# A change to a kernel

A Trainium2 kernel in raw Bass. Each change is traced through the code before it is run; then its result is given, and at the end why.

## The inputs

From the reference program:

~~~python
D_MODEL = 1024
BATCH = 1
SEQ = 512
DEPTH = 4
N_MIXERS = 3
N_HEADS = 16
HEAD_DIM = 64
Q_DIM = N_HEADS * HEAD_DIM
N_KV_HEADS = 4
GQA_GROUP = N_HEADS // N_KV_HEADS
WINDOW = 128
BLOCK = 128
GMLP_WIDTH = D_MODEL
GMLP_CHUNK = 128
GMLP_GROUPS = 8
GMLP_GROUP_DIM = GMLP_WIDTH // GMLP_GROUPS
KV_RANK = 128
IDX_HEADS = 8
IDX_DIM = 64
TOPK_MAX = 256
REL_BUCKETS = 32
REL_MAX_DIST = 128
D_FF = 2816
CONV_WIDTH = 3
EPS = 1e-6
SWA_IN = (N_HEADS + 2 * N_KV_HEADS) * HEAD_DIM
DSA_SPLITS = (Q_DIM, Q_DIM + KV_RANK, Q_DIM + KV_RANK + IDX_HEADS * IDX_DIM, Q_DIM + KV_RANK + IDX_HEADS * IDX_DIM + IDX_DIM)
DSA_IN = DSA_SPLITS[3] + IDX_HEADS
kernel_name = 'hybrid_swa_gmlp_dsa_convffn'
~~~

The reference program's inputs, by name, type and shape:

~~~text
x: float32 [1, 512, 1024]
rel_bias: float32 [32, 16]
l0_norm_pre_mix: float32 [1024]
l0_norm_post_mix: float32 [1024]
l0_attn_w_in: float32 [1024, 1536]
l0_attn_sinks: float32 [16]
l0_attn_w_out: float32 [1024, 1024]
l0_norm_pre_ffn: float32 [1024]
l0_norm_post_ffn: float32 [1024]
l0_ffn_w_up: float32 [1024, 5632]
l0_ffn_conv_w: float32 [3, 5632]
l0_ffn_conv_b: float32 [5632]
l0_ffn_w_down: float32 [2816, 1024]
l1_norm_pre_mix: float32 [1024]
l1_norm_post_mix: float32 [1024]
l1_gmlp_w_in: float32 [1024, 2048]
l1_gmlp_ln_g: float32 [1024]
l1_gmlp_ln_b: float32 [1024]
l1_gmlp_w_s: float32 [8, 128, 128]
l1_gmlp_b_s: float32 [8, 128]
l1_gmlp_w_out: float32 [1024, 1024]
l1_norm_pre_ffn: float32 [1024]
l1_norm_post_ffn: float32 [1024]
l1_ffn_w_up: float32 [1024, 5632]
l1_ffn_conv_w: float32 [3, 5632]
l1_ffn_conv_b: float32 [5632]
l1_ffn_w_down: float32 [2816, 1024]
l2_norm_pre_mix: float32 [1024]
l2_norm_post_mix: float32 [1024]
l2_dsa_w_in: float32 [1024, 1736]
l2_dsa_kv_norm: float32 [128]
l2_dsa_kidx_norm: float32 [64]
l2_dsa_w_uk: float32 [128, 16, 64]
l2_dsa_w_uv: float32 [128, 16, 64]
l2_dsa_w_out: float32 [1024, 1024]
l2_norm_pre_ffn: float32 [1024]
l2_norm_post_ffn: float32 [1024]
l2_ffn_w_up: float32 [1024, 5632]
l2_ffn_conv_w: float32 [3, 5632]
l2_ffn_conv_b: float32 [5632]
l2_ffn_w_down: float32 [2816, 1024]
l3_norm_pre_mix: float32 [1024]
l3_norm_post_mix: float32 [1024]
l3_attn_w_in: float32 [1024, 1536]
l3_attn_sinks: float32 [16]
l3_attn_w_out: float32 [1024, 1024]
l3_norm_pre_ffn: float32 [1024]
l3_norm_post_ffn: float32 [1024]
l3_ffn_w_up: float32 [1024, 5632]
l3_ffn_conv_w: float32 [3, 5632]
l3_ffn_conv_b: float32 [5632]
l3_ffn_w_down: float32 [2816, 1024]
~~~

## The kernel

This version passes the check below. Parts that the changes do not touch are left out, as marked.

~~~python
import math
from contextlib import ExitStack
import numpy as np
import concourse.bass as bass
from concourse import mybir
P = 128
D = 1024
SEQ = 512
DEPTH = 4
KT = D // P
TT = SEQ // P
HEADS = 16
HD = 64
KV_HEADS = 4
PAIRS = HEADS // 2
# ... lines 16 to 34 left out
DOUBLES = UNITS // 2
# ... lines 36 to 41 left out
    at = np.arange(REV)
# ... lines 43 to 52 left out
def build(nc, slabs, x_in, gains, conv, sinks, rel_bias, onehot, wsT, ln_g, ln_b, b_s, kv_g, kidx_g, out):
# ... lines 54 to 59 left out
    with ExitStack() as ctx:
        def sb(name, shape, dt=f32):
            return ctx.enter_context(nc.sbuf_tensor(name, shape, dt))
        def sem(name):
            return ctx.enter_context(nc.semaphore(name))
# ... lines 65 to 75 left out
        vbuf = sb("vbuf", [P, TT, D])
# ... lines 77 to 87 left out
        kidx_gain = sb("kidx_gain", [P, HD])
# ... lines 89 to 102 left out
        ps = ctx.enter_context(nc.psum_tensor("ps", [P, 8, SEQ], f32))
# ... lines 104 to 144 left out
        q_ev = sem("q_ev")
# ... lines 146 to 158 left out
        sw_exp = sem("sw_exp")
        sw_recip = sem("sw_recip")
        sw_norm = sem("sw_norm")
        sw_pT = sem("sw_pT")
        sw_pT_ev = sem("sw_pT_ev")
# ... lines 164 to 169 stand in the diff
        bn2 = sem("bn2")
        bn_ms = sem("bn_ms")
        bn_rt = sem("bn_rt")
        bn_r = sem("bn_r")
        ln1 = sem("ln1")
# ... lines 175 to 201 left out
        K_AT, Q_AT, QI_AT, SC_AT, KI_AT = 8, 16, 0, 4, 7
# ... lines 203 to 215 left out
        for L, (b, kind) in enumerate(zip(BASE, KINDS)):
# ... lines 217 to 231 left out
        def weight_pair(part, n):
            if early(n):
                b = max(b for b in EARLY_TILES if b <= n)
                start = SEQ * EARLY_TILES[b][(n - b) // 2] + 2 * D * part
                return flat_act_r[:, start:start + 2 * D].rearrange("p (s d) -> p s d", s=2)
            return (w_hi, w_lo)[part][:, n % RING:n % RING + 2, :]
        def weight(part, c):
            if early(c):
                n = max(b for b in EARLY_TILES if b <= c)
                return weight_pair(part, c - (c - n) % 2)[:, (c - n) % 2, :]
            return (w_hi, w_lo)[part][:, c % RING, :]
# ... lines 243 to 248 left out
        def toks(t):
            return slice(t * P, (t + 1) * P)
# ... lines 251 to 261 left out
        def at_places(flat, start, d, i):
            first, second = ((t + 1) * P for t in at_tiles(d))
            start, w = (start, first) if i == 0 else (start + 2 * first, second)
            return flat[:, start:start + 2 * w].rearrange("p (e c) -> p e c", e=2)
        def at_scored(d, i):
            return at_places(flat_act, AT_SET * (d % 3), d, i)
        def at_probs_T(d, i):
            return at_places(flat_work, AT_SET * (d % 3), d, i)
        IDX_STEPS = (TT - 1) * IDX_HEADS // 2
        IDX_FILL = {1: ((4, 2, 6),), 3: ((4, 6, 8), (5, 0, 2)), 5: ((5, 2, 4),), 8: ((5, 4, 8),)}
# ... lines 272 to 278 stand in the diff
        def tiles_of(d):
            return 2 * (d % 2), 2 * (d % 2) + 1
        def width(b):
            return len(window(b)) * P
        def sw_pair(d):
# ... lines 284 to 287 left out
        def sw_own(d):
            start = 16 * (P + 1) + SEQ * (d % 3)
            return flat_work[:, start:start + SEQ].rearrange("p (b e c) -> p b e c", b=2, e=2)
        def sw_previous(d):
            return vbuf[:, d % 3, SEQ // 2:SEQ // 2 + SEQ].rearrange("p (b e c) -> p b e c", b=2, e=2)
# ... lines 293 to 298 stand in the diff
            return h_hi[:, c - 2, :], h_lo[:, c - 2, :]
        block = ctx.enter_context(nc.Block())
        @block.sync
        def _(sp):
            def load_x(t):
# ... lines 304 to 314 left out
            def ring_slabs(first, end):
                loops = (end - first) // RAW
                with sp.Fori(0, loops) as i:
                    for r in range(RAW):
                        ring(first + r, i)
                for c in range(first + RAW * loops, end):
# ... lines 321 to 327 left out
            for L, kind in enumerate(KINDS):
# ... lines 329 to 360 left out
        def _(pool):
# ... lines 362 to 376 left out
            def swa_probs(L):
                s, a = ATT[L] // 2, ATT[L]
                D0 = DOUBLES * s
# ... lines 380 to 383 left out
                def part(d):
                    first = 1 if d % 2 == 0 else 0
                    own, previous = (places[:, first:2, :, :].rearrange("p b e c -> p (b e) c")
                                     for places in (sw_own(d), sw_previous(d)))
                    pool.wait_ge(sw_pT_ev, D0 + d + 1)
                    if d >= 3:
                        pool.wait_ge(sw_values, D0 + d - 2)
                    pool.affine_select(out=previous, in_=own, compare_op=ALU.is_gt, fill=0.0, base=0,
                                       pattern=[[0, 2 * (2 - first)], [-1, P]], channel_multiplier=1).then_inc(sw_parted, 1)
                    pool.affine_select(out=own, in_=own, compare_op=ALU.is_ge, fill=0.0, base=0,
                                       pattern=[[0, 2 * (2 - first)], [1, P]], channel_multiplier=-1).then_inc(sw_parted, 1)
                pool.wait_ge(nsink_made, 1)
                pool.wait_ge(q_ev, PAIRS * a + 1)
                def normalise(d):
                    b = tiles_of(d)[0]
                    pool.wait_ge(sw_recip, D0 + d + 1)
                    probs = sw_pair(d)[:, :, :, 0:P]
                    pool.tensor_tensor(probs, probs, rden[:, b:b + 2, :].unsqueeze(3).to_broadcast([P, 2, 2, P]), ALU.mult)\
# ... lines 402 to 413 left out
            def at_probs(n):
                for d in range(DOUBLES):
                    pool.wait_ge(at_recip, d + 1)
                    for i, b in enumerate(at_tiles(d)):
                        j, probs = 2 * (d % 2) + i, at_scored(d, i)
# ... lines 419 to 449 left out
        def _(sc):
            squares = [0]
            def split_hi(c, i=0):
# ... lines 453 to 457 left out
                sc.activation(w_hi[:, c % RING, :], raw[:, c % RAW, :], ACT.Copy).then_inc(hi_made, 1)
            def split_early(c):
                n = max(b for b in EARLY_TILES if b <= c)
                sc.wait_ge(early_in[c - n], 16 * passed(n))
                sc.activation(weight(0, c), early_raw[:, c - n, :], ACT.Copy).then_inc(early_hi, 1)
# ... lines 463 to 480 left out
            def norms(k, n):
                post, pre = k > 0, k < 2 * DEPTH
                def root(places, source, column, done):
# ... lines 484 to 488 left out
                    sc.activation(rt[:, column:column + 1], ss[:, column:column + 1], ACT.Sqrt,
                                  bias=eps[:, 0:1], scale=1.0 / D).then_inc(done, 1)
# ... lines 491 to 502 left out
                def hi(t):
                    sc.wait_ge(xn_T, TT * k + t + 1)
                    sc.activation(h_hi[:, :, toks(t)], ps[:, 2 * t:2 * t + 2, :].rearrange(
                        "p a (k t) -> p (a k) t", t=P), ACT.Copy).then_inc(h_hi_made, 1)
# ... lines 507 to 509 left out
                def last_tile():
                    t = TT - 1
                    for half in range(2):
# ... lines 513 to 517 left out
                        sc.activation(work[:, 1, half * SEQ:(half + 1) * SEQ], ps[:, 2 * t + half, :], ACT.Square,
                                      accum_out=ss[:, t + 4 * half:t + 4 * half + 1]).then_inc(squared, 1)
# ... lines 520 to 522 left out
                    sc.activation(rt[:, t:t + 1], ss[:, t + 4:t + 5], ACT.Sqrt, bias=ms[:, t:t + 1], scale=1.0 / D)\
# ... lines 524 to 529 left out
                elif pre:
# ... lines 531 to 534 left out
                for stage, number in order:
                    stage(number)
                    if k == 0 and stage is split_hi and number == n:
                        sc.wait_ge(rows_mm, 1)
                        sc.activation(flat_act[0:HEADS, D:D + 2 * REV].rearrange("p (t c) -> p t c", t=2),
                                      ps[0:HEADS, 6:8, 0:REV], ACT.Copy).then_inc(rows_sb, 1)
# ... lines 541 to 547 left out
            def down(n0, tiles, ready, r0, parts=0, first=False):
                def a_part(c, i=0):
                    sc.wait_ge(ready, 4 * i + (r0 + c + 1))
                    if c < tiles - 4 and not (isinstance(i, int) and 4 * i + c < 2):
                        sc.wait_ge(w_used, 4 * i + (n0 + c - 1))
                    sc.wait_ge(consts_in, 16 * EXTRA)
                    sc.activation(input_places(c, tiles)[0], act[:, 4 * i + c, :], ACT.Copy).then_inc(a_hi_made, 1)
                if first:
                    a_part(0)
                    a_part(1)
                    return
                loops = (tiles - 5) // 4
                if loops:
                    with sc.Fori(0, loops) as i:
                        for j in range(4):
                            a_part(j + 2, i)
                            split_hi(n0 + j + AHEAD, i)
                for c in range(4 * loops, tiles - 6):
                    a_part(c + 2)
                    split_hi(n0 + c + AHEAD)
                for c in range(tiles - 4, tiles):
                    a_part(c)
# ... lines 570 to 577 left out
            def attention(L):
                n, a = BASE[L], ATT[L]
                nw = n + IN_SLABS[2]
                def evac_pT(d):
# ... lines 582 to 587 left out
                    sc.activation(at_probs_T(d, 0), ps[:, 4:6, 0:w], ACT.Copy).then_inc(at_pT_ev[0], 1)
                def exps(d):
                    for i in range(2):
                        j, scored = 2 * (d % 2) + i, at_scored(d, i)
                        sc.wait_ge(at_added, 2 * d + i + 1)
                        for e in range(2):
                            last = sc.activation(scored[:, e, :], scored[:, e, :], ACT.Exp, bias=negm[:, j, e:e + 1],
                                                 scale=-1.0, accum_out=den[:, j, e:e + 1])
                    last.then_inc(at_exp, 1)
                def a_part(c):
                    sc.wait_ge(at_o_ev, 2 * c + 2)
                    if c == 2:
                        sc.wait_ge(w_used, nw)
                    sc.activation(sw_outputs(c)[0], act[:, Q_AT + c, :], ACT.Copy).then_inc(a_hi_made, 1)
                for d in range(DOUBLES + AT_VALUES_LAG + 1):
                    if AT_LAG < d < DOUBLES + AT_LAG:
                        evac_pT(d - AT_LAG)
                    if d in AT_A_HI:
                        a_part(AT_A_HI[d])
                    if d < DOUBLES:
                        exps(d)
                    if d == 1:
                        sc.wait_ge(w_used, nw)
                        sc.activation(act[:, Q_AT + PAIRS - 1, :], ps[:, 7, :], ACT.Copy, scale=HD ** -0.5).then_inc(q_ev, 1)
# ... lines 612 to 617 left out
                for c in range(4):
                    split_hi(nw + c + AHEAD)
                root_table()
            def swa_mix(L):
                n, s = BASE[L], ATT[L] // 2
# ... lines 623 to 629 stand in the diff
                        sc.wait_ge(sw_values, D0 + d - 2)
                    sc.activation(sw_own(d), ps[:, SW_PT, :].rearrange("p (b e c) -> p b e c", b=2, e=2), ACT.Copy)\
                      .then_inc(sw_pT_ev, 1)
                def exps(d):
                    sc.wait_ge(sw_sink, D0 + d + 1)
                    for i, b in enumerate(tiles_of(d)):
                        sc.wait_ge(sw_added, 2 * (D0 + d) + i + 1)
                        for e in range(2):
                            places = sw_scored(d, i)[:, e, :]
                            last = sc.activation(places, places, ACT.Exp, bias=negm[:, b, e:e + 1], scale=-1.0,
                                                 accum_out=den[:, b, e:e + 1])
                    last.then_inc(sw_exp, 1)
                def a_part(c):
                    sc.wait_ge(sw_o_ev, PAIRS * s + c + 1)
# ... lines 644 to 657 stand in the diff
                    for d in (2 * m, 2 * m + 1):
# ... lines 659 to 667 stand in the diff
                a_part(6)
                evac_pT(DOUBLES - 1)
                a_part(7)
                for j in range(EARLY):
                    split_early(nw + OUT_SLABS + j)
# ... lines 673 to 675 left out
            def gmlp_in(L):
                n = BASE[L]
                for p in range(4):
                    sc.wait_ge(w_used, n + 2 * p + 2)
                    b = 2 * (p % 2)
                    sc.activation(vbuf[:, :, 256 * p:256 * p + 256],
# ... lines 682 to 685 left out
                for g in range(GROUPS):
# ... lines 687 to 692 left out
                    if g == GROUPS - 2:
                        down(n + IN_SLABS[1], OUT_SLABS, mix_u, 0, first=True)
            def dsa_in(L):
# ... lines 696 to 702 left out
                for t in range(TT):
                    last = sc.activation(work[:, 1, SEQ + HD * t:SEQ + HD * t + HD], pin[:, t, P:P + HD], ACT.Square,
# ... lines 705 to 708 left out
                def evac_qi(m):
                    sc.wait_ge(w_used, n + 2 + m + 1)
                    sc.activation(act[:, QI_AT + m, :], ps[:, 2 + m, :], ACT.Copy).then_inc(qi_ev, 1)
# ... lines 712 to 720 left out
                for i in range(IDX_STEPS):
                    if i == 2:
                        sc.wait_ge(ix_T, 2)
                        sc.activation(a_hi[:, 0, :], ps[:, 6, :], ACT.Copy).then_inc(c_hi_made, 1)
# ... lines 725 to 731 left out
                def evac_q(m, used):
                    sc.wait_ge(w_used, used)
                    sc.activation(act[:, Q_AT + m, :], ps[:, 4 + m % 4, :], ACT.Copy, scale=HD ** -0.5).then_inc(q_ev, 1)
                    split_hi(used - 1 + AHEAD)
                evac_q(0, n + 7)
                for o in range(16):
# ... lines 738 to 741 left out
                    dst = act[:, K_AT + o, :] if o < 8 else vbuf[:, (o - 8) // 2, (o % 2) * SEQ:(o % 2 + 1) * SEQ]
                    sc.activation(dst, ps[:, o % 4, :], ACT.Copy).then_inc(kvp_ev, 1)
                    if o % 8 == 7:
                        split_hi(n + 7 + o // 8 + AHEAD)
                for m in range(1, PAIRS - 1):
                    evac_q(m, n + 9 + m)
            def ffn_up(L, n0):
                def pair(c, i=0):
                    par = c % 2
                    n = 4 * i + (n0 + 2 * c)
                    for e in range(2):
# ... lines 753 to 757 left out
                        sc.activation(work[:, par, e * SEQ:(e + 1) * SEQ], ps[:, 2 * par + e, :], ACT.Identity,
                                      bias=conv_sb[:, L, t, 3:4], scale=conv_sb[:, L, t, 2:3]).then_inc(tap2, 1)
# ... lines 760 to 808 left out
        def _(ve):
# ... lines 810 to 822 left out
            def norms(k, n):
# ... lines 824 to 837 left out
                def add(t):
                    ve.wait_ge(post_y, p0 + t + 1)
                    ve.tensor_tensor(x[:, t, :], x[:, t, :], work[:, 0, :], ALU.add).then_inc(x_new, 1)
# ... lines 841 to 852 left out
                def last_tile():
                    t = TT - 1
                    ve.wait_ge(squared, SQUARES + 1)
                    ve.tensor_scalar(ms[:, t:t + 1], ss[:, t:t + 1], 1.0 / D, EPS, ALU.mult, ALU.add).then_inc(tail_ms, 1)
                    ve.wait_ge(x_new, p0 + t)
                    for half in range(2):
                        ve.wait_ge(squared, SQUARES + 1 + half)
                        cols = slice(half * SEQ, (half + 1) * SEQ)
                        ve.tensor_tensor(work[:, 0, cols], ps[:, 2 * t + half, :], g_post[:, cols], ALU.mult).then_inc(tail_z, 1)
# ... lines 862 to 864 left out
                    for half in range(2):
                        ve.wait_ge(tail_z, half + 1)
                        cols = slice(half * SEQ, (half + 1) * SEQ)
                        ve.scalar_tensor_tensor(x[:, t, cols], work[:, 0, cols], rinv[:, t:t + 1], x[:, t, cols],
                                                ALU.mult, ALU.add).then_inc(x_new, 1)
# ... lines 870 to 881 left out
            def down(n0, tiles, a0, first=False):
                def a_part(c, i=0):
                    hi, lo = input_places(c, tiles)
                    ve.wait_ge(a_hi_made, 4 * i + (a0 + c + 1))
                    ve.tensor_tensor(lo, act[:, 4 * i + c, :], hi.bitcast(f32), ALU.subtract).then_inc(a_made, 1)
# ... lines 887 to 907 left out
            def attention(L):
                n, a = BASE[L], ATT[L]
                nw = n + IN_SLABS[2]
                def scored(d, i):
# ... lines 912 to 917 left out
                    if tail:
                        for e in range(2):
                            h = 2 * m + e
                            ve.tensor_tensor_reduce(
                                places[:, e, 0:tail], ps[:, 2 * i + e, 0:tail], bias[:, h, 0:1].to_broadcast([P, tail]),
                                scale=-1.0, scalar=3.0e38, op0=ALU.add, op1=ALU.min,
                                accum_out=mx[:, j, e:e + 1]).then_inc(at_tail, 1)
                    for e in range(2):
# ... lines 926 to 928 left out
                        last = ve.tensor_tensor_reduce(
                            places[:, e, tail:w], ps[:, 2 * i + e, tail:w], bias[:, h, near - (w - tail):near],
                            scale=-1.0, scalar=mx[:, j, e:e + 1] if tail else 3.0e38, op0=ALU.add, op1=ALU.min,
# ... lines 932 to 946 left out
                def evac_o(d):
                    tiles = slice(0, TT, 3) if d % 2 == 0 else slice(1, 3)
                    ve.wait_ge(at_values, d + 1)
                    ve.tensor_copy(act[:, Q_AT + d // 2, :].rearrange("p (t c) -> p t c", c=P)[:, tiles, :],
                                   ps[:, AT_OUT, :].rearrange("p (t c) -> p t c", c=P)[:, tiles, :]).then_inc(at_o_ev, 1)
                def a_part(c):
                    hi, lo = sw_outputs(c)
                    ve.wait_ge(a_hi_made, 30 * L + c + 1)
                    ve.tensor_tensor(lo, act[:, Q_AT + c, :], hi.bitcast(f32), ALU.subtract).then_inc(a_made, 1)
                ve.wait_ge(bias_ready, BIAS_READY[a])
                ve.wait_ge(mask_made, TT - 1)
                for d in range(DOUBLES + AT_VALUES_LAG + 2):
# ... lines 959 to 970 left out
                    if AT_VALUES_LAG <= d < DOUBLES + AT_VALUES_LAG:
                        evac_o(d - AT_VALUES_LAG)
                    if d in AT_A_LO:
                        a_part(AT_A_LO[d])
# ... lines 975 to 978 left out
            def swa_mix(L):
                n, a = BASE[L], ATT[L]
                s, nq, nw = a // 2, n + 4, n + 12
                D0 = DOUBLES * s
                def scored(d):
                    first = 1 if d % 2 == 0 else 0
                    ve.wait_ge(sw_scores, D0 + d + 1)
                    both = sw_scores_of(d)[:, :, 2 * P * first:].rearrange("p e (b w c) -> p e b w c", w=2, c=P)
                    ve.copy_predicated(both[:, :, :, 0, :],
                                       keep_cur.unsqueeze(1).unsqueeze(1).to_broadcast([P, 2, 2 - first, P]),
                                       both[:, :, :, 1, :]).then_inc(sw_merged, 1)
                    if d >= 4:
                        ve.wait_ge(sw_pT, D0 + d - 3)
                    for i, b in enumerate(tiles_of(d)):
                        if i == first:
                            ve.wait_ge(sw_merged, D0 + d + 1)
                        for e in range(2):
                            h = 2 * (d // 2) + e
                            last = ve.tensor_tensor_reduce(
                                sw_scored(d, i)[:, e, 0:P], sw_scores_of(d)[:, e, 2 * P * i:2 * P * i + P],
                                bias[:, h, P:2 * P] if b == 0 else bias[:, h, 0:P],
                                scale=-1.0, scalar=nsink[:, s, h:h + 1], op0=ALU.add, op1=ALU.min,
                                accum_out=negm[:, b, e:e + 1])
                        last.then_inc(sw_added, 1)
                def recip(d):
                    b = tiles_of(d)[0]
                    ve.wait_ge(sw_exp, D0 + d + 1)
                    if d >= 2:
                        ve.wait_ge(sw_norm, D0 + d - 1)
# ... lines 1008 to 1014 stand in the diff
                    ve.tensor_tensor(lo, act[:, c, :], hi.bitcast(f32), ALU.subtract).then_inc(a_made, 1)
                for g in range(2):
                    ve.wait_ge(w_used, n + g + 1)
                    for e in range(2):
                        for half in range(2):
                            last = ve.tensor_copy(act[HD * half:HD * half + HD, K_AT + 2 * g + e, :],
                                                  ps[HD * e:HD * e + HD, g, :])
                    split_lo(n + g + AHEAD)
                ve.wait_ge(w_used, n + 4)
                ve.tensor_copy(vbuf[:, :, 0:256], ps[:, 2:4, :].rearrange("p a (t c) -> p (a t) c", c=256))\
# ... lines 1025 to 1027 left out
                    ve.tensor_scalar(nsink[:, :, :], sink_sb[:, :, :], -1.0, None, ALU.mult).then_inc(nsink_made, 1)
                split_lo(n + 2 + AHEAD)
                split_lo(n + 3 + AHEAD)
                split_lo(nq + AHEAD)
                ve.wait_ge(nsink_made, 1)
# ... lines 1033 to 1038 stand in the diff
                        a_part(3)
                    scored(2 * m + 1)
                    recip(2 * m)
                    if m in (2, 3):
                        a_part(m - 2)
# ... lines 1044 to 1051 stand in the diff
                evac_o(PAIRS - 1)
                a_part(7)
                for j in range(EARLY):
                    split_early(nw + OUT_SLABS + j)
                for c in range(4):
                    split_lo(nw + c + AHEAD)
            def gmlp_in(L):
# ... lines 1059 to 1063 left out
                for t in range(TT):
                    for q in range(2):
                        last = ve.bn_stats(bnst[:, t, q, :], vbuf[:, t, q * SEQ:(q + 1) * SEQ])
# ... lines 1067 to 1072 left out
                ve.tensor_scalar(ms[:, 8:8 + TT], bnag[:, :, 1], 1.0, EPS, ALU.mult, ALU.add).then_inc(bn_ms, 1)
# ... lines 1074 to 1076 left out
                for t in range(TT):
                    ve.tensor_scalar(vbuf[:, t, :], vbuf[:, t, :], bnag[:, t, 0:1], rinv[:, 8 + t:9 + t],
# ... lines 1079 to 1082 left out
                for t in range(TT):
                    ve.wait_ge(ln1, t + 1)
                    ve.tensor_tensor(two(vbuf[:, t, :]), two(vbuf[:, t, :]), LNG, ALU.mult).then_inc(ln2, 1)
                split_lo(n + 10 + AHEAD)
                for t in range(TT):
                    ve.wait_ge(ln2, t + 1)
                    ve.tensor_tensor(two(vbuf[:, t, :]), two(vbuf[:, t, :]), LNB, ALU.add).then_inc(ln_done, 1)
                split_lo(n + 11 + AHEAD)
                for g in range(GROUPS):
                    tmp = work[:, 0, SEQ * (g % 2):SEQ * (g % 2) + SEQ]
                    ve.wait_ge(mix_done, g + 1)
                    ve.tensor_tensor(tmp.rearrange("p (n t) -> p n t", t=P),
                                     ps[:, 4 + g % 4, :].rearrange("p (n t) -> p n t", t=P),
                                     BS[:, g:g + 1, :].to_broadcast([P, TT, P]), ALU.add).then_inc(mix_b, 1)
# ... lines 1097 to 1101 left out
                    if g == 6:
                        down(n + IN_SLABS[1], OUT_SLABS, 30 * L, first=True)
                split_lo(n + 14 + AHEAD)
                split_lo(n + 15 + AHEAD)
            def dsa_in(L):
# ... lines 1107 to 1109 left out
                kn = work[:, 0, SEQ:D].rearrange("p (t e c) -> p t e c", e=2, c=HD)
# ... lines 1111 to 1113 left out
                ve.tensor_scalar(ms[:, 8:12], ss[:, 8:12], 1.0 / P, EPS, ALU.mult, ALU.add)
                ve.tensor_scalar(ms[:, 12:16], ss[:, 12:16], 1.0 / HD, EPS, ALU.mult, ALU.add).then_inc(ix_ms, 1)
                ve.tensor_scalar(wi[:, :, :], pin[:, :, P + HD:P + HD + IDX_HEADS],
                                 IDX_HEADS ** -0.5 * HD ** -0.5, None, ALU.mult)
# ... lines 1118 to 1120 left out
                for t in range(TT):
                    last = ve.scalar_tensor_tensor(
                        kn[:, t, :, :], pin[:, t, P:P + HD].unsqueeze(1).to_broadcast([P, 2, HD]), rinv[:, 12 + t:13 + t],
                        kidx_gain[:, :].unsqueeze(1).to_broadcast([P, 2, HD]), ALU.mult, ALU.mult)
# ... lines 1125 to 1131 left out
                for i in range(IDX_STEPS):
# ... lines 1133 to 1139 left out
                    for e in range(2):
# ... lines 1141 to 1144 left out
                        else:
                            ve.wait_ge(isc_sum, r if e else r - 2 * (TT - 1) + 2)
                            ve.scalar_tensor_tensor(score, relu, wi[:, b, h:h + 1], score, ALU.mult, ALU.add)\
# ... lines 1148 to 1164 left out
            def ffn_up(L, n0):
                def pair(c, i=0):
                    par = c % 2
                    u0 = 4 * i + (UP_SLABS * L + 2 * c)
                    for tap, done, before, sh in ((1, tap1, tap2, 1), (0, tap0, tap1, 2)):
                        for e in range(2):
# ... lines 1171 to 1173 left out
                            ve.scalar_tensor_tensor(y, ps[:, 2 * par + e, 0:SEQ - sh], conv_sb[:, L, t, tap:tap + 1], y,
                                                    ALU.mult, ALU.add).then_inc(done, 1)
# ... lines 1176 to 1207 left out
        def _(pe):
            def forward(c, i, bank, part=range(KT)):
                s = c % RING
                if part[0] == 0:
                    pe.wait_ge(lo_made, 4 * i + made(c))
                for k in part:
                    hi, lo = w_hi[:, s, k * P:(k + 1) * P], w_lo[:, s, k * P:(k + 1) * P]
                    pe.matmul(ps[:, bank, :], hi, h_hi[:, k, :], start=k == 0, stop=False)
                    pe.matmul(ps[:, bank, :], hi, h_lo[:, k, :], start=False, stop=False)
                    last = pe.matmul(ps[:, bank, :], lo, h_hi[:, k, :], start=False, stop=k == KT - 1)
                if part[-1] == KT - 1:
                    last.then_inc(w_used, 1)
# ... lines 1220 to 1263 left out
            def down(n0, tiles, a0, free, k):
# ... lines 1265 to 1276 left out
                def tile(c, i=0):
                    arrived(c, i)
                    first = isinstance(i, int) and c + 4 * i == 0
# ... lines 1280 to 1313 left out
            def norms_and(k, n, kinds):
                def part(g, half):
# ... lines 1316 to 1369 left out
            def attention(L, k):
                n, a = BASE[L], ATT[L]
                nw = n + IN_SLABS[2]
                def scores(d):
                    m = d // 2
                    pe.wait_ge(q_ev, PAIRS * a + m + 1)
# ... lines 1376 to 1386 left out
                    for i, b in enumerate(at_tiles(d)):
                        w = (b + 1) * P
                        for e in range(2):
                            rows = slice(HD * e, HD * e + HD)
                            last = pe.matmul(ps[:, 2 * i + e, 0:w], act[rows, Q_AT + m, toks(b)], act[rows, K_AT + m, 0:w],
                                             start=b == 0, stop=True)
                        last.then_inc(at_scores, 1)
                def transposes_of(d):
                    for i, b in enumerate(at_tiles(d)):
                        w = (b + 1) * P
                        if d == 0 and i == 1:
                            pe.wait_ge(q_ev, PAIRS * (a + 1))
# ... lines 1399 to 1406 left out
                def values(d):
                    if d >= 1:
                        pe.wait_ge(at_o_ev, d)
                    for i, b in enumerate(at_tiles(d)):
                        pe.wait_ge(at_pT_ev[i], d + 1)
                        for t in range(b + 1):
                            for e in range(2):
                                h = 2 * (d // 2) + e
                                last = pe.matmul(ps[HD * e:HD * e + HD, AT_OUT, toks(b)], vbuf[:, t, HD * h:HD * h + HD],
                                                 at_probs_T(d, i)[:, e, toks(t)], start=t == 0, stop=t == b)
                    last.then_inc(at_values, 1)
                for d in range(DOUBLES + AT_VALUES_LAG):
                    if AT_LAG <= d < DOUBLES + AT_LAG:
                        transposes_of(d - AT_LAG)
                    if d == 0:
                        pe.wait_ge(q_ev, PAIRS * a + 4)
                    if d in AT_LAST_QUERY:
                        forward(n + 15, 0, 7, AT_LAST_QUERY[d])
# ... lines 1425 to 1442 left out
            def swa_mix(L, k):
                n, a = BASE[L], ATT[L]
                s, nq, nw = a // 2, n + 4, n + 12
                D0 = DOUBLES * s
                def scores(d):
# ... lines 1448 to 1450 left out
                    if d % 2 == 0:
                        pe.wait_ge(q_ev, PAIRS * a + m + 1)
                    if d >= 2:
                        pe.wait_ge(sw_added, 2 * (D0 + d - 1))
                    for i, b in enumerate(tiles_of(d)):
                        t0, w = window(b)[0], width(b)
                        for half in range(2):
                            start, end = (HD if b and half else 0), (w if half else w - HD)
                            queries_of = slice(b * P + HD * half, b * P + HD * half + HD)
                            for e in range(2):
                                rows = slice(HD * e, HD * e + HD)
                                last = pe.matmul(
                                    sw_scores_of(d)[HD * half:HD * half + HD, e, 2 * P * i + start:2 * P * i + end],
                                    act[rows, Q_AT + m, queries_of],
                                    act[rows, K_AT + m // 2, t0 * P + start:t0 * P + end], start=True, stop=True)
                    last.then_inc(sw_scores, 1)
                def transposes_of(d):
                    pe.wait_ge(sw_norm, D0 + d + 1)
                    if d >= 1:
                        pe.wait_ge(sw_pT_ev, D0 + d)
                    for i, b in enumerate(tiles_of(d)):
                        for e in range(2):
                            last = pe.transpose(ps[:, SW_PT, (2 * i + e) * P:(2 * i + e + 1) * P],
                                                sw_scored(d, i)[:, e, 0:P], ident[:, :])
                    last.then_inc(sw_pT, 1)
                def values(m):
                    g = m // 2
                    if m >= 1:
                        pe.wait_ge(sw_o_ev, PAIRS * s + m)
                    for d in (2 * m, 2 * m + 1):
                        pe.wait_ge(sw_parted, 2 * (D0 + d + 1))
                        for i, b in enumerate(tiles_of(d)):
                            for t in window(b):
                                probs = sw_own(d) if t == b else sw_previous(d)
                                for e in range(2):
                                    last = pe.matmul(ps[HD * e:HD * e + HD, SW_OUT, toks(b)],
# ... lines 1487 to 1500 stand in the diff
                queries(1, begin)
                for m in range(PAIRS):
                    scores(2 * m)
                    scores(2 * m + 1)
                    if m >= 1:
                        transposes_of(2 * m - 2)
                        if m == 1:
                            queries(2, second)
                        elif m + 1 < PAIRS:
# ... lines 1510 to 1515 stand in the diff
                    if m == 0:
                        queries(1, rest)
                        queries(2, begin)
                    elif m == 1:
                        queries(2, last)
                    elif m + 1 < PAIRS:
                        queries(m + 1, rest)
                    else:
# ... lines 1524 to 1530 stand in the diff
                block_of(0, 0)
                block_of(1, 0)
                transposes_of(DOUBLES - 1)
                block_of(2, 0)
                block_of(3, 0)
                block_of(0, 1)
                block_of(1, 1)
                values(PAIRS - 1)
# ... lines 1539 to 1541 left out
                pe.wait_ge(sw_o_ev, PAIRS * (s + 1))
# ... lines 1543 to 1545 left out
            def gmlp_in(L):
                n = BASE[L]
                def mix(g):
# ... lines 1549 to 1552 left out
                    for c in range(TT):
                        last = pe.matmul(ps[:, 4 + g % 4, toks(c)], vbuf[:, c, g * P:(g + 1) * P], WS[:, g, :],
# ... lines 1555 to 1559 left out
                for g in range(GROUPS):
# ... lines 1561 to 1564 left out
                    forward(n + 8 + g, 0, g % 4)
# ... lines 1566 to 1568 left out
            def dsa_in(L):
                n, a = BASE[L], ATT[L]
                def small_transposes(part):
                    pe.wait_ge(ix_n, 2 - part)
                    for t in range(TT):
                        last = pe.transpose(ps[:, 6 + part, toks(t)],
                                            work[:, 0, part * SEQ + t * P:part * SEQ + (t + 1) * P], ident[:, :])
                    last.then_inc(ix_T, 1)
                small_transposes(1)
                forward(n + 4, 0, 4, range(0, 2))
                pe.wait_ge(ki_made, 1)
                for i in range(IDX_STEPS):
# ... lines 1581 to 1584 left out
                    for e in range(2):
                        rows = slice(HD * e, HD * e + HD)
# ... lines 1587 to 1589 left out
                    for slab, first, end in IDX_FILL.get(i, ()):
                        forward(n + slab, 0, slab, range(first, end))
                    if i == 8:
                        pe.wait_ge(qi_ev, 3)
                        forward(n + 6, 0, 4, range(0, 1))
                    if i == 1:
                        small_transposes(0)
                forward(n + 6, 0, 4, range(1, KT))
                pe.wait_ge(c_made, 1)
                for o in range(16):
# ... lines 1600 to 1606 left out
                    if o < 8:
                        cols = slice(m * P, (m + 1) * P)
                        parts = [(w_hi[:, s, cols], a_hi[:, 0, :]), (w_hi[:, s, cols], a_lo[:, 0, :]),
                                 (w_lo[:, s, cols], a_hi[:, 0, :])]
                    else:
                        cols = slice((m % 2) * SEQ, (m % 2 + 1) * SEQ)
                        parts = [(a_hi[:, 0, toks(m // 2)], w_hi[:, s, cols]), (a_hi[:, 0, toks(m // 2)], w_lo[:, s, cols]),
                                 (a_lo[:, 0, toks(m // 2)], w_hi[:, s, cols])]
                    for q, (lhs, rhs) in enumerate(parts):
                        last = pe.matmul(ps[:, o % 4, :], lhs, rhs, start=q == 0, stop=q == 2)
                    last.then_inc(w_used if m == 7 else kvp_mm, 1)
                for m in range(1, PAIRS - 1):
                    if m == 1:
                        pe.wait_ge(qi_ev, IDX_HEADS // 2)
                    if m >= 4:
                        pe.wait_ge(q_ev, PAIRS * a + m - 3)
                    forward(n + 8 + m, 0, 4 + m % 4)
            def ffn_up(L, n0):
                def pair(c, i=0):
                    par = c % 2
                    pe.wait_ge(tap0, 4 * i + (UP_SLABS * L + 2 * c - 2))
                    forward(n0 + 2 * c, i, 2 * par)
                    forward(n0 + 2 * c + 1, i, 2 * par + 1)
# ... lines 1630 to 1664 left out
def lay_out(inputs):
    def forward(w):
        n = w.shape[1] // P
        return list(w.reshape(KT, P, n, P).transpose(2, 1, 0, 3).reshape(n, P, D))
# ... lines 1669 to 1716 left out
~~~

## The check

Each version is built for the chip and then run in the instruction-level simulator with its race detector on. The run must end, and the outputs must be finite and agree with the reference within bounds. A version can fail by a data race, a semaphore race, a deadlock, NaN or inf, wrong values, a read of memory that it has not written, or a refusal by the build. The simulator fills memory that was never written with NaN and refuses most reads of bytes that still belong to an earlier tile.

## Change 1, to the kernel above

~~~diff
--- before.py
+++ after.py
@@ -164,6 +164,7 @@
         sw_merged = sem("sw_merged")
         sw_parted = sem("sw_parted")
         sw_values = sem("sw_values")
+        sw_last_ev = sem("sw_last_ev")
         sw_o_ev = sem("sw_o_ev")
         v_ev = sem("v_ev")
         bn1 = sem("bn1")
@@ -272,7 +273,8 @@
         mask = g_pre[:, 0:(TT - 1) * SEQ // 2].bitcast(bf16).rearrange("p (t c) -> p t c", c=SEQ)
         def idx_step(i):
             return i // (TT - 1), i % (TT - 1) + 1
-        SW_Q, SW_OUT, SW_PT = 4, 6, 7
+        SW_Q, SW_OUT, SW_OUT_LAST, SW_PT = 4, 6, 5, 7
+        SW_SPLIT = PAIRS - 2
         keep_cur = same_tile[:, :].bitcast(mybir.dt.int32)
         def window(b):
             return [t for t in (b - 1, b) if t >= 0]
@@ -293,6 +295,8 @@
         def sw_scores_of(d):
             bank = 2 * (d % 2)
             return ps[:, bank:bank + 2, :]
+        def sw_query_bank(m):
+            return SW_Q + (m == 1)
         def sw_outputs(c):
             if c < 2:
                 return a_hi[:, c, :], a_lo[:, c, :]
@@ -623,7 +627,7 @@
                 D0, nq, nw = DOUBLES * s, n + 4, n + 12
                 def evac_q(m):
                     sc.wait_ge(w_used, nq + m + 1)
-                    sc.activation(act[:, Q_AT + m, :], ps[:, SW_Q + m % 2, :], ACT.Copy, scale=HD ** -0.5).then_inc(q_ev, 1)
+                    sc.activation(act[:, Q_AT + m, :], ps[:, sw_query_bank(m), :], ACT.Copy, scale=HD ** -0.5).then_inc(q_ev, 1)
                 def evac_pT(d):
                     sc.wait_ge(sw_pT, D0 + d + 1)
                     if d >= 3:
@@ -644,14 +648,15 @@
                     if c == 2:
                         sc.wait_ge(w_used, nw)
                     sc.activation(sw_outputs(c)[0], act[:, c, :], ACT.Copy).then_inc(a_hi_made, 1)
+                def evac_last(m):
+                    sc.wait_ge(sw_values, D0 + 2 * m + 2)
+                    sc.activation(act[:, m, :], ps[:, SW_OUT_LAST, :], ACT.Copy).then_inc(sw_last_ev, 1)
                 for c in range(4):
                     split_hi(n + c + AHEAD)
                 evac_q(0)
                 split_hi(nq + AHEAD)
                 exp_table()
                 for m in range(PAIRS):
-                    if m in (2, 3):
-                        a_part(m - 2)
                     if m == PAIRS - 1:
                         a_part(2)
                         a_part(3)
@@ -659,9 +664,13 @@
                         if m >= 1:
                             evac_pT(d - 2)
                         exps(d)
+                        if d in (4, 6):
+                            a_part(m - 2)
                     if m + 1 < PAIRS:
                         evac_q(m + 1)
                         split_hi(nq + m + 1 + AHEAD)
+                    if 1 <= m <= SW_SPLIT:
+                        evac_last(m - 1)
                 a_part(4)
                 a_part(5)
                 evac_pT(DOUBLES - 2)
@@ -1008,7 +1017,11 @@
                     ve.reciprocal(rden[:, b:b + 2, :], den[:, b:b + 2, :]).then_inc(sw_recip, 1)
                 def evac_o(m):
                     ve.wait_ge(sw_values, D0 + 2 * m + 2)
-                    ve.tensor_copy(act[:, m, :], ps[:, SW_OUT, :]).then_inc(sw_o_ev, 1)
+                    if m < SW_SPLIT:
+                        ve.wait_ge(sw_last_ev, SW_SPLIT * s + m + 1)
+                        ve.tensor_tensor(act[:, m, :], act[:, m, :], ps[:, SW_OUT, :], ALU.add).then_inc(sw_o_ev, 1)
+                    else:
+                        ve.tensor_copy(act[:, m, :], ps[:, SW_OUT, :]).then_inc(sw_o_ev, 1)
                 def a_part(c):
                     hi, lo = sw_outputs(c)
                     ve.wait_ge(a_hi_made, 30 * L + c + 1)
@@ -1033,6 +1046,8 @@
                 ve.wait_ge(bias_ready, BIAS_READY[a])
                 for m in range(PAIRS):
                     scored(2 * m)
+                    if m >= 2:
+                        evac_o(m - 2)
                     if m == PAIRS - 1:
                         split_lo(nq + m + AHEAD)
                         a_part(2)
@@ -1044,8 +1059,7 @@
                     if 1 <= m < PAIRS - 1:
                         split_lo(nq + m + AHEAD)
                     recip(2 * m + 1)
-                    if m >= 1:
-                        evac_o(m - 1)
+                evac_o(PAIRS - 2)
                 a_part(4)
                 a_part(5)
                 a_part(6)
@@ -1487,14 +1501,36 @@
                                                      vbuf[:, t, HD * g:HD * g + HD], probs[:, i, e, :],
                                                      start=t == window(b)[0], stop=t == b)
                         last.then_inc(sw_values, 1)
+                def values_by_halves(m):
+                    g = m // 2
+                    first, last = (slice(HD * half, HD * half + HD) for half in range(2))
+                    if m >= 1:
+                        pe.wait_ge(sw_o_ev, PAIRS * s + m)
+                    for d in (2 * m, 2 * m + 1):
+                        pe.wait_ge(sw_parted, 2 * (D0 + d + 1))
+                        for i, b in enumerate(tiles_of(d)):
+                            own, previous = sw_own(d)[:, i], sw_previous(d)[:, i]
+                            for wide, narrow in ((True, False), (False, True)) if b else ((True, False),):
+                                for half, (keys, bank) in enumerate(((first, SW_OUT), (last, SW_OUT_LAST))):
+                                    if b == 0 or wide == (half == 0):
+                                        t, probs = b, own
+                                    else:
+                                        t, probs = b - 1, previous
+                                    queries_of = slice(0, P) if wide else (first, last)[half]
+                                    for e in range(2):
+                                        done = pe.matmul(
+                                            ps[HD * e:HD * e + HD, bank, b * P + queries_of.start:b * P + queries_of.stop],
+                                            vbuf[keys, t, HD * g:HD * g + HD], probs[keys, e, queries_of],
+                                            start=wide, stop=not wide or b == 0)
+                        done.then_inc(sw_values, 1)
                 def block_of(c, t):
                     return out_block(nw, c, t)
                 def arrived(c):
                     out_arrived(L, nw, c)
                 def queries(m, part):
                     if part[0] == 0 and m >= 2:
-                        pe.wait_ge(q_ev, PAIRS * a + m - 1)
-                    forward(nq + m, 0, SW_Q + m % 2, part)
+                        pe.wait_ge(q_ev, PAIRS * a + (1 if m == 2 else m))
+                    forward(nq + m, 0, sw_query_bank(m), part)
                 begin, rest = range(2), range(2, KT)
                 second, last = range(2, 4), range(4, KT)
                 queries(0, range(KT))
@@ -1510,6 +1546,7 @@
                             queries(m + 1, begin)
                         else:
                             pe.wait_ge(q_ev, PAIRS * (a + 1))
+                            pe.wait_ge(sw_last_ev, SW_SPLIT * (s + 1))
                             arrived(0)
                             block_of(0, 2)
                         transposes_of(2 * m - 1)
@@ -1524,7 +1561,9 @@
                         for c in range(1, 4):
                             arrived(c)
                             block_of(c, 2)
-                    if m >= 1:
+                    if 1 <= m <= SW_SPLIT:
+                        values_by_halves(m - 1)
+                    elif m > SW_SPLIT:
                         values(m - 1)
                 transposes_of(DOUBLES - 2)
                 pe.wait_ge(sw_added, 2 * DOUBLES * (s + 1))
~~~

### Trace

1. Hunks in order.
- New semaphore `sw_last_ev`.
- `SW_OUT_LAST = 5` and `SW_SPLIT = PAIRS - 2 = 6`.
- `sw_query_bank(m)`: bank 5 for pair 1, bank 4 for all others (before, 4 and 5 alternated).
- `evac_q` reads that bank.
- `evac_last(m)`, ScalarE: bank 5 to `act[:, m, :]`, increments `sw_last_ev`.
- Scalar loop: `a_part(0)` and `a_part(1)` move behind `exps(4)` and `exps(6)`; `evac_last(m - 1)` added for m = 1..6.
- Vector `evac_o`: for m < 6 it adds bank 6 onto `act[:, m, :]`; it moves one iteration later, behind `scored(2 * m)`.
- TensorE `values_by_halves`: 64-row matmuls into banks 6 and 5.
- `queries`: new wait value and bank.
- A wait on `sw_last_ev` before `block_of(0, 2)`; the halves form is chosen for m = 1..6.

2. Does the split cover every needed product? Take b = 1.
- Wide, half 0: own keys 0-63, all 128 queries, bank 6.
- Wide, half 1: `wide == (half == 0)` is false, so previous keys 64-127, all queries, bank 5.
- Narrow, half 0: previous keys 0-63, queries 0-63, bank 6.
- Narrow, half 1: own keys 64-127, queries 64-127, bank 5.

Omitted are previous keys 0-63 for queries 64-127 and own keys 64-127 for queries 0-63. The selects keep previous only where key > query and own only where query >= key, so both omitted blocks are zero. For b = 0 only the wide pass runs, over own keys in both halves. That is the old product, and `sw_previous` is not read for tile 0. The sum of the banks equals the old result.

3. Do the accumulation bits survive? In bank 6, columns b*128.., the wide matmul has `start=True`, and the narrow one follows with `start=False` into a subset of the same columns. The Trainium skill's PSUM page says a first matmul clears bits over the whole bank on the quadrants written, not the data. e = 0 writes partitions 0-63 and e = 1 writes 64-127, which are different quadrants. Half 1's start falls in bank 5. Tile b's narrow pass is issued before the next tile's start, so no open group loses its bits. `sw_scores_of` plays no part, being in banks 0-3.

4. Row tiles: keys 0-63 and keys 64-127 are different row tiles, and the same page makes two row tiles of one tiling mode writing one bank and quadrant at the same time a collision. Here `first` always pairs with `SW_OUT` and `last` with `SW_OUT_LAST`. Operands agree: `vbuf[keys, ...]` and `probs[keys, ...]` start on the same partition, 0 or 64, and output starts at 0 or 64. The choice of banks settles it.

5. Bank 5 before `values_by_halves(0)`: it holds query pair 1. At m = 1 TensorE first runs `scores(2)`, which waits `q_ev >= PAIRS * a + 2`, after `evac_q(1)` read bank 5. Ordered.

6. Bank 4 reuse. `queries(2, begin)` waits for 1, so `evac_q(0)` is done. `queries(3, begin)`, at m = 2, waits for 3, so `evac_q(2)` has read the bank. `queries(7, begin)` waits for 7, which `scores(12)` already required. `evac_q(2)` sits at the end of scalar trip 1 and needs only `w_used` from `queries(2, last)` in TensorE trip 1. No cycle.

7. Bank 5 between pairs: `values_by_halves(m)` waits `sw_o_ev >= PAIRS * s + m`. That comes from `evac_o(m - 1)`, which waited `sw_last_ev >= 6s + m`, raised by `evac_last(m - 1)`. Both banks are therefore drained. At m = 7 the wait `SW_SPLIT * (s + 1)` stands before `block_of(0, 2)` and is met by `evac_last(0..5)`. The banks inside `out_block` are left out; `norms` reads tile t at banks 2t and 2t+1, which suggests 4 and 5, both covered. `values(6)` uses bank 6 only and waits for `evac_o(5)`.

8. `act[:, m, :]`: ScalarE writes, VectorE reads and rewrites after `sw_last_ev`, and `a_part(m)` reads after `sw_o_ev`. The VectorE add has one PSUM and one SBUF tensor input, both at partition 0, which the skill's PSUM page allows. `ACT.Copy` from PSUM on ScalarE is legal. No reuse of that slot occurs between.

9. Deadlock, trip 1. `evac_last(0)` waits for two values increments. `values_by_halves(0)` needs `sw_parted` for d = 0, 1, hence `evac_pT(0)` and `evac_pT(1)`, both earlier in scalar trip 1. It follows `queries(2, last)`, fed by weights split earlier. Trip 2: `a_part(0)` follows `exps(4)` and needs `evac_o(0)`, which VectorE runs right after `scored(4)`; `evac_last(0)` is already done. VectorE's own `a_part(0)` comes after `recip(4)`, behind `evac_o(0)`. Open.

10. Middle trip 4: `evac_last(3)` needs values through d = 7, so `evac_o(2)` (vector trip 4, after `scored(8)`) and `part(7)`, from `evac_pT(7)` in scalar trip 4. Pool's interleaving is left out. Could it put `normalise(10)` before `part(7)`? The passing vector loop had `evac_o(3)` at the end of trip 4, ahead of `scored(10)`, and `normalise(10)` depends on `scored(10)`; such an order would already have hung. That dependency excludes it.

11. Last trip: `evac_last(5)` ends scalar trip 6, after `evac_q(7)`. VectorE trip 7 runs `scored(14)`, `evac_o(5)`, `a_part(2)`, `a_part(3)`. Scalar parts 2 and 3 need `evac_o(2)` and `evac_o(3)`, from vector trips 4 and 5. TensorE's `arrived(1..3)` then proceeds, and `values(6)` feeds the trailing `evac_o(6)` before scalar `a_part(6)`. `evac_o(7)` follows `a_part(6)` on VectorE, as before. The chain ends.

12. What did the removed `evac_o` at a trip's end protect? `scored(2m + 2)` now runs earlier. Its score slots are guarded by `sw_pT >= D0 + d - 3`. `negm` is guarded because `recip(2m)` waited `sw_exp`. `rden` is guarded by `sw_norm`. For `sw_own`, `evac_pT(d)` still waits `sw_values >= D0 + d - 2`; at d = 13 that is 11, and 12 exist after TensorE trip 6. Nothing relied on the moved wait.

13. Counts per layer: `sw_values` rises once per d in both forms, since `done.then_inc` is inside the d loop. The skill's TensorE page says MATMULs complete in program order, so the last matmul's increment covers both row tiles. `sw_last_ev` rises 6 per layer, matching `SW_SPLIT * s` as base, and only ScalarE raises it. The `[:, i]` partial index leaves `[P, 2, 128]`, used as `probs[keys, e, queries_of]`. Whether the builder takes a short index is not shown, but it is ordinary indexing.

14. Weighing: no printed line leads to a fault. The riskiest new access is the bank 5 write by `values_by_halves`, closed at the start by the `q_ev` wait in `scores(2)`, between pairs by `sw_o_ev`, and at the end by `pe.wait_ge(sw_last_ev, SW_SPLIT * (s + 1))`. The remaining doubt lies in pool's hidden order and `out_block`'s hidden banks. The forecast is that the version passes.

Verdict before the run: it passes the check (chance of passing: 84 in 100).

### Result

The version passed the check. It also gave the right result on a Trainium2 chip.

## Why change 1 passed

A near version was refused by the build:

~~~text
AssertionError: tensor_tensor: in0 and in1 cannot both be in PSUM; an instruction reads at most one non-scalar input from PSUM (copy one to SBUF first)
  line 811, in build: @block.vector
  line 1203, in _: swa_mix(L)
  line 1054, in swa_mix: evac_o(m - 1)
  line 1015, in evac_o: ve.tensor_tensor(act[:, m, :], ps[:, SW_OUT, :], ps[:, SW_OUT_LAST, :], ALU.add).then_inc(sw_o_ev, 1)
~~~

From that version to this one (the hunks that bear on the fault; 4 others are left out):

~~~diff
--- before.py
+++ after.py
@@ -165,4 +165,5 @@
         sw_parted = sem("sw_parted")
         sw_values = sem("sw_values")
+        sw_last_ev = sem("sw_last_ev")
         sw_o_ev = sem("sw_o_ev")
         v_ev = sem("v_ev")
@@ -648,4 +649,7 @@
                         sc.wait_ge(w_used, nw)
                     sc.activation(sw_outputs(c)[0], act[:, c, :], ACT.Copy).then_inc(a_hi_made, 1)
+                def evac_last(m):
+                    sc.wait_ge(sw_values, D0 + 2 * m + 2)
+                    sc.activation(act[:, m, :], ps[:, SW_OUT_LAST, :], ACT.Copy).then_inc(sw_last_ev, 1)
                 for c in range(4):
                     split_hi(n + c + AHEAD)
@@ -663,7 +665,11 @@
                             evac_pT(d - 2)
                         exps(d)
+                        if d in (4, 6):
+                            a_part(m - 2)
                     if m + 1 < PAIRS:
                         evac_q(m + 1)
                         split_hi(nq + m + 1 + AHEAD)
+                    if 1 <= m <= SW_SPLIT:
+                        evac_last(m - 1)
                 a_part(4)
                 a_part(5)
@@ -1013,5 +1019,6 @@
                     ve.wait_ge(sw_values, D0 + 2 * m + 2)
                     if m < SW_SPLIT:
-                        ve.tensor_tensor(act[:, m, :], ps[:, SW_OUT, :], ps[:, SW_OUT_LAST, :], ALU.add).then_inc(sw_o_ev, 1)
+                        ve.wait_ge(sw_last_ev, SW_SPLIT * s + m + 1)
+                        ve.tensor_tensor(act[:, m, :], act[:, m, :], ps[:, SW_OUT, :], ALU.add).then_inc(sw_o_ev, 1)
                     else:
                         ve.tensor_copy(act[:, m, :], ps[:, SW_OUT, :]).then_inc(sw_o_ev, 1)
~~~

The easiest place to break was the sum of the two partial products. `values_by_halves` leaves one part in bank 6 (`SW_OUT`) and the other in bank 5 (`SW_OUT_LAST`), and VectorE has to add them.

The near version did it in one instruction, with `ps[:, SW_OUT, :], ps[:, SW_OUT_LAST, :]` as its two inputs. The build refused it: "in0 and in1 cannot both be in PSUM". The message names that line. The rule is stated by both the message and the Trainium skill's PSUM page, which adds that on a chip the second PSUM input reads as zeros with no error. Run on a chip, that line would by the page have dropped bank 5's part; not run.

In the passing version ScalarE first does `sc.activation(act[:, m, :], ps[:, SW_OUT_LAST, :], ACT.Copy).then_inc(sw_last_ev, 1)`, for pairs 0 to 5. VectorE then adds `act[:, m, :]`, in SBUF, to `ps[:, SW_OUT, :]`: one PSUM input.

The split adds a dependency between engines. `ve.wait_ge(sw_last_ev, SW_SPLIT * s + m + 1)` orders the add after the copy. `sw_o_ev` rises only after the add, so TensorE's wait for it also covers ScalarE's read of bank 5 before the next pair.

The trace in hindsight. Step 8 decided it: it checked the add's operands, "one PSUM and one SBUF tensor input", and the order through `sw_last_ev`; step 7 closed the reuse of both banks. Step 10 inferred Pool's order without its loop, and step 7 guessed `out_block`'s banks from the lines of `norms`; both rested partly on left-out lines. The pass settles for the simulator that the run ends, that no race is found there, and that the index `[:, i]` builds. The chip run gave the right result.

To carry over. When a change splits one PSUM result over two banks and sums them on VectorE, check that the add reads at most one tensor from PSUM, and that the copy of the other bank to SBUF is waited for before the add and before the bank is written again.
